# A change to a kernel

A Trainium2 kernel in Tile for eight cores. Each change is traced through the code before it is run; then its result is given, and at the end why.

## The inputs

From the reference program:

~~~python
D_MODEL = 2048
BATCH = 1
SEQ = 512
DEPTH = 1
CHUNK = 64
Q_BLOCK = 128
D_MIX = D_MODEL
HGRN_WIDTH = D_MIX // 2
HGRN_DK = 128
HGRN_HEADS = HGRN_WIDTH // HGRN_DK
HGRN_DV = HGRN_WIDTH // HGRN_HEADS
FOX_WIDTH = D_MIX - HGRN_WIDTH
FOX_HEAD_DIM = 128
FOX_HEADS = FOX_WIDTH // FOX_HEAD_DIM
D_FF = ((8 * D_MODEL // 3 + 255) // 256) * 256
CONV_WIDTH = 3
EPS = 1e-6
FOX_GATE_BIAS_OFFSET = 2.0
IN_SIZES = (HGRN_HEADS * HGRN_DK, HGRN_HEADS * HGRN_DK, HGRN_WIDTH, HGRN_WIDTH,
            FOX_WIDTH, FOX_WIDTH, FOX_WIDTH, FOX_HEADS)
D_IN = sum(IN_SIZES)
kernel_name = "hymba_hgrn2_fox_convffn_block"
_drawn_inputs = setup_float32
def setup_float32(seed: int = 0) -> dict:
    key = jax.random.key(0)
    ks = jax.random.split(key, 16)
    nrm = lambda k, shape, s: jax.random.normal(k, shape, jnp.float32) * s
    return {
        'x': nrm(ks[0], (BATCH, SEQ, D_MODEL), 1.0),
        'norm1_gain': 1.0 + nrm(ks[1], (DEPTH, D_MODEL), 0.02),
        'w_in': nrm(ks[2], (DEPTH, D_MODEL, D_IN), D_MODEL ** -0.5),
        'hgrn_lb_param': nrm(ks[3], (DEPTH + 1, HGRN_HEADS * HGRN_DK), 0.5),
        'hgrn_norm_gain': 1.0 + nrm(ks[4], (DEPTH, HGRN_DV), 0.02),
        'fox_gate_bias': FOX_GATE_BIAS_OFFSET + nrm(ks[5], (DEPTH, FOX_HEADS), 0.1),
        'w_out': nrm(ks[6], (DEPTH, D_MIX, D_MODEL), D_MIX ** -0.5),
        'norm2_gain': 1.0 + nrm(ks[7], (DEPTH, D_MODEL), 0.02),
        'w_ffn_gate': nrm(ks[8], (DEPTH, D_MODEL, D_FF), D_MODEL ** -0.5),
        'w_ffn_up': nrm(ks[9], (DEPTH, D_MODEL, D_FF), D_MODEL ** -0.5),
        'ffn_conv_w': nrm(ks[10], (DEPTH, CONV_WIDTH, D_FF), CONV_WIDTH ** -0.5),
        'ffn_conv_b': nrm(ks[11], (DEPTH, D_FF), 0.02),
        'w_ffn_down': nrm(ks[12], (DEPTH, D_FF, D_MODEL), D_FF ** -0.5),
        'final_norm_gain': 1.0 + nrm(ks[13], (D_MODEL,), 0.02),
    }
def setup_float32(seed=0):
    import zlib
    import numpy as np
    out = dict(_drawn_inputs(seed))
    spreads = {}
    factors = {'norm1_gain': 2.73,
     'hgrn_norm_gain': 6.597,
     'fox_gate_bias': 3.868,
     'norm2_gain': 4.107,
     'ffn_conv_b': 6.111,
     'final_norm_gain': 2.776}
    for name, (base, spread) in spreads.items():
        noise = np.random.default_rng([zlib.crc32(name.encode()), seed]).standard_normal(out[name].shape)
        drawn = base * np.exp(spread * noise) if base else spread * noise
        out[name] = __import__('jax').numpy.asarray(drawn.astype(out[name].dtype))
    for name, factor in factors.items():
        out[name] = (out[name] * factor).astype(out[name].dtype)
    return out
def setup_inputs():
    return {k: jnp.asarray(v).astype(jnp.bfloat16) for k, v in setup_float32(0).items()}
~~~

## The kernel

This version passes the check below. Parts that the changes do not touch are left out, as marked.

~~~python
from concourse import mybir
import concourse.bass as bass
BF = mybir.dt.bfloat16
F32 = mybir.dt.float32
Alu = mybir.AluOpType
Act = mybir.ActivationFunctionType
AX = mybir.AxisListType
GROUPS = [list(range(8))]
EPS = 1e-6
BIG = float(2 ** 60)
def input_shard_spec():
    S = ("core_a", "core_b", "hbm")
    return {
        "norm1_gain": (None, "hbm"),
        "hgrn_lb_param": (None, S),
        "fox_gate_bias": (None, S),
        "w_out": (None, None, S),
        "norm2_gain": (None, S),
        "w_ffn_gate": (None, None, S),
        "w_ffn_up": (None, None, S),
        "ffn_conv_w": (None, None, S),
        "ffn_conv_b": (None, S),
# ... lines 23 to 25 left out
def kernel(tc, ins, outs):
# ... lines 27 to 34 left out
    with main_stack:
# ... lines 36 to 41 left out
        PSB = {"pj": 3, "hgA": 1, "hgB": 1, "po": 1, "ps": 1, "pv": 1}
        def bank(tag, name):
            return psE.tile([128, 512], F32, name=name, tag=tag, bufs=PSB[tag])
        def bankh(tag, name):
            return psE.tile([128, 1024], BF, name=name, tag=tag, bufs=PSB[tag])
        def big(name):
            return psA.tile([128, 512], F32, name=name, tag="big", bufs=5)
        def small(name):
            return psA.tile([128, 512], F32, name=name, tag="small", bufs=3)
        ident = cst.tile([128, 128], BF, name="ident")
        identf = cst.tile([128, 128], F32, name="identf")
        onesf = cst.tile([128, 128], F32, name="onesf")
        onesb = cst.tile([128, 128], BF, name="onesb")
        nto = cst.tile([128, 256], BF, name="nto")
        negm = cst.tile([128, 128], BF, name="negm")
        hmask = cst.tile([128, 128], BF, name="hmask")
        rmask = cst.tile([128, 512], F32, name="rmask")
        epst = cst.tile([128, 1], F32, name="epst")
# ... lines 60 to 67 left out
        pool.affine_select(out=nto[:, 0:128], in_=nto[:, 0:128], pattern=[[1, 128]], compare_op=Alu.is_ge,
                           fill=0.0, base=0, channel_multiplier=-1)
        pool.memset(negm[:], 0.0)
        pool.affine_select(out=negm[:], in_=negm[:], pattern=[[-1, 128]], compare_op=Alu.is_ge,
                           fill=-1e30, base=0, channel_multiplier=1)
        pool.affine_select(out=hmask[:], in_=onesb[:], pattern=[[1, 128]], compare_op=Alu.is_ge,
                           fill=0.0, base=0, channel_multiplier=-1)
        pool.memset(hmask[0:64, 64:128], 0.0)
        pool.memset(rmask[:], 1.0)
        pool.memset(rmask[:].rearrange("p (n c) -> p n c", c=64)[:, :, 0:1], 0.0)
        prm1 = cst.tile([8, 128], BF, name="prm1")
        prm2 = cst.tile([8, 128], BF, name="prm2")
        convr = cst.tile([4, 704], BF, name="convr")
        fbias = cst.tile([128, 1], BF, name="fbias")
        fgain = cst.tile([128, 256], BF, name="fgain")
        act.preload_act_table_set("natural_log_exp_and_others")
        def load_params():
            act.dma_start(out=prm1[:], in_=ins["norm1_gain"][0].rearrange("(k p) -> k p", p=128))
        def load_params2():
            act.dma_start(out=prm2[2:4, :], in_=ins["hgrn_lb_param"][:, :])
            act.dma_start(out=prm2[4:5, :], in_=ins["hgrn_norm_gain"][:, :])
            act.dma_start(out=prm2[0:2, :], in_=ins["norm2_gain"][0].rearrange("(k p) -> k p", p=128))
            with nc.allow_non_contiguous_dma("scalar broadcast"):
                act.dma_start(out=fbias[:], in_=ins["fox_gate_bias"][0].partition_broadcast(128))
        x = ins["x"][0]
        w_in = ins["w_in"][0]
        xs = early.tile([128, 2048], BF, name="xs")
        hsend = [early.tile([128, 512 + 2 * q], BF, name="hsend%d" % q) for q in range(2)]
        hT = [early.tile([128, 8, 512 + 2 * q], BF, name="hT%d" % q) for q in range(2)]
        recv1 = [early.tile([128, 8, 512], BF, name="recv1_%d" % h) for h in range(2)]
        recv2 = [wp.tile([128, 8, 516], BF, name="recv2_%d" % h) for h in range(2)]
        OFF = {"qa": 0, "f": 1024, "ia": 2048, "g": 3072, "qb": 4096, "kb": 5120, "vb": 6144, "fb": 7168}
        wt = {c: early.tile([128, 16, 128], BF, name="w_" + c) for c in ("f", "qa", "kb", "qb", "g")}
        wia = early.tile([128, 16, 129], BF, name="wia")
        wvb = early.tile([128, 16, 128], BF, name="wvb")
        w_out_sb = early.tile([128, 16, 256], BF, name="w_out_sb")
        xo = early.tile([128, 4, 256], BF, name="xo")
        def load_w(dst, c, n=128):
            idx = bass.ds(pid + OFF[c], 1) if n == 1 else bass.ds(pid * 128 + OFF[c], 128)
            return sp.dma_start(out=dst, in_=w_in[:, idx].rearrange("(k p) f -> p k f", p=128))
        def load_wk(dst, c, k0, n):
            return sp.dma_start(out=dst[:, k0:k0 + n, 0:128], in_=w_in[128 * k0:128 * (k0 + n), bass.ds(
                pid * 128 + OFF[c], 128)].rearrange("(k p) f -> p k f", p=128))
# ... lines 111 to 120 left out
        load_params2()
        ppid = pool.partition_id()
        pool.tensor_copy(wia[:, :, 128:129], fball[:, :, bass.ds(ppid, 1)])
        def load_f2(after):
            pace([load_wk(wia, "ia", k, 4) for k in (0, 8)] + [load_wk(wt["f"], "f", k, 4) for k in (4, 12)], after)
# ... lines 126 to 146 left out
        def load_u8(*after):
            ld = sp.dma_start(out=wu[:, 8:16, 0:256], in_=u_in[:, 8:16, 0:256])
            for a in after:
                pace([ld], a)
        def load_mid(after):
            loads = [sp.dma_start(out=wg[:, 0:8, 256:640], in_=g_in[:, 0:8, 256:640]),
                     sp.dma_start(out=wu[:, 0:8, 256:640], in_=u_in[:, 0:8, 256:640])]
            pace(loads, after)
        def pace(loads, after):
            dep = mybir.DependencyInfo(mybir.DependencyClass.Sync, mybir.DependencyReason.DATA)
            for ld in loads:
                tc.add_manual_dep(ld.ins, after.ins.name, dep, reason="keep the exchange ahead of the loads")
        wg = wp.tile([128, 16, 640], BF, name="wg")
        wu = wp.tile([128, 16, 640], BF, name="wu")
        wgu = wp.tile([128, 16, 128], BF, name="wgu")
        wdt = wp.tile([128, 4, 256], BF, name="wdt")
# ... lines 163 to 165 left out
        def load_rest(after):
            loads = []
            loads.append(sp.dma_start(out=wg[:, 8:16, 256:640], in_=g_in[:, 8:16, 256:640]))
            loads.append(sp.dma_start(out=wu[:, 8:16, 256:640], in_=u_in[:, 8:16, 256:640]))
            for par in range(2):
                loads.append(sp.dma_start(out=wdt[64 * par:64 * par + 64, :, :],
                                          in_=d_in.rearrange("(a two q) f -> two q a f", two=2, q=704)[par, 640:704]))
            loads.append(sp.dma_start(out=fgain[:], in_=ins["final_norm_gain"][:].partition_broadcast(128)))
            pace(loads, after)
        def load_wd(r):
            return sp.dma_start(out=wd[:, r], in_=d_in[r * 704:r * 704 + 640, :].rearrange("(j p) f -> p j f", p=128))
        rsb = early.tile([128, 512], F32, name="rsb")
        rcol = cst.tile([128, 4], F32, name="rcol")
        kT = cst.tile([128, 512], BF, name="kT")
        vtm = cst.tile([128, 4, 256], BF, name="vtm")
        negc = cst.tile([128, 512], F32, name="negc")
        zf = cst.tile([128, 4], F32, name="zf")
        x1T = cst.tile([128, 2, 512], BF, name="x1T")
        aT = cst.tile([128, 6, 514], BF, name="aT")
        rs2b = [cst.tile([128, 256], F32, name="rs2b%d" % h) for h in range(2)]
        send1 = [cst.tile([128, 512], BF, name="send1_%d" % h) for h in range(2)]
        send2 = [cst.tile([128, 516], BF, name="send2_%d" % h) for h in range(2)]
        send3 = [cst.tile([128, 6, 256], BF, name="send3_%d" % h) for h in range(2)]
        send4 = [cst.tile([128, 258 if b < 3 else (194, 66)[b - 3]], BF, name="send4_%d" % b) for b in range(5)]
        prmc = cst.tile([128, 24], F32, name="prmc")
# ... lines 191 to 193 left out
        fbf = cst.tile([128, 1], F32, name="fbf")
        lbt = cst.tile([128, 8], F32, name="lbt")
        lb2 = cst.tile([128, 2], F32, name="lb2")
        lb, oml = lb2[:, 0:1], lb2[:, 1:2]
        convc = cst.tile([128, 6, 4], F32, name="convc")
        def prep_gain1():
            pp = bankh("ps", "pp1")
            pe.transpose(pp[:, 0:8], prm1[:], ident[0:8, 0:8])
            dve.tensor_copy(prmc[:, 0:8], pp[:, 0:8])
        def prep_lb():
            pp = bankh("ps", "pp2")
            pe.transpose(pp[:, 16:24], prm2[:], ident[0:8, 0:8])
            yield
            dve.tensor_copy(prmc[:, 16:21], pp[:, 16:21])
            dve.tensor_copy(fbf[:], fbias[:])
            dve.tensor_tensor(out=lbt[:, 0:1], in0=prmc[:, 18:19], in1=prmc[:, 19:20], op=Alu.max)
            dve.tensor_tensor(out=lbt[:, 1:2], in0=prmc[:, 18:19], in1=lbt[:, 0:1], op=Alu.subtract)
            dve.tensor_tensor(out=lbt[:, 2:3], in0=prmc[:, 19:20], in1=lbt[:, 0:1], op=Alu.subtract)
            act.activation(lbt[:, 3:5], lbt[:, 1:3], Act.Exp)
            yield
            dve.tensor_tensor(out=lbt[:, 5:6], in0=lbt[:, 3:4], in1=lbt[:, 4:5], op=Alu.add)
            dve.reciprocal(lbt[:, 6:7], lbt[:, 5:6])
            dve.tensor_tensor(out=lb2[:, 0:1], in0=lbt[:, 3:4], in1=lbt[:, 6:7], op=Alu.mult)
            dve.tensor_tensor(out=lb2[:, 1:2], in0=lbt[:, 4:5], in1=lbt[:, 6:7], op=Alu.mult)
        def prep_conv():
            convp = small("convp")[:].bitcast(BF)
            for j in range(6):
                n = 128 if j < 5 else 64
                pe.transpose(convp[0:n, 4 * j:4 * j + 4], convr[:, 128 * j:128 * j + n], ident[0:4, 0:4])
            dve.tensor_copy(convc[:, 0:5, :], convp[:, 0:20].rearrange("p (j c) -> p j c", c=4))
            dve.tensor_copy(convc[0:64, 5, :], convp[0:64, 20:24])
        def rstd_cols(dst, src, n):
            lnv = sc.tile([128, 2], F32, name="lnv", tag="lnv", bufs=2)
            act.activation(lnv[:], src, Act.Ln, bias=epst[:], scale=1.0 / n)
            act.activation(dst, lnv[:], Act.Exp, scale=-0.5)
        def diag(cols):
            dgs = []
            for i in range(2):
                dg = sc.tile([128, 128], F32, name="dg", tag="dg", bufs=2)
                dve.tensor_scalar(out=dg[:], in0=identf[:], scalar1=cols[:, i:i + 1], scalar2=None, op0=Alu.mult)
                dgs.append(dg)
            return dgs
        LATE = ("ur", "t", "fe", "fs", "jk")
        def t32(tag, bufs=1):
            return (sc if tag in LATE else early).tile([128, 256], F32, name=tag, tag=tag, bufs=bufs)
        def t16(tag, bufs=1):
            return (sc if tag in LATE else early).tile([128, 256], BF, name=tag, tag=tag, bufs=bufs)
        SCALE = 128.0 ** -0.5
# ... lines 242 to 245 left out
        def step_sides():
            for g in list(sides):
                try:
                    next(g)
                except StopIteration:
                    sides.remove(g)
        def idle(n):
            for _ in range(n):
                yield
        def until(*names):
            while not all(n in flags for n in names):
                yield
        def softsig(e, z):
            act.activation(e[:], z, Act.Exp, scale=-1.0)
            yield
            dve.tensor_scalar(out=e[:], in0=e[:], scalar1=BIG, scalar2=1.0, op0=Alu.min, op1=Alu.add)
            yield
            act.activation(e[:], e[:], Act.Ln)
            act.activation(e[:], e[:], Act.Exp, scale=-1.0)
            yield
        def bank_pj(name, half=False):
            while ctl["live"] >= 3:
                step_sides()
            ctl["live"] += 1
            return bankh("pj", name) if half else bank("pj", name)
        def pre_norm():
            ss = sc.tile([128, 4], F32, name="ss", tag="ss")
# ... lines 273 to 276 left out
            for q in range(2):
                p = bankh("pj", "xt")
                for kk in range(4):
                    o = 512 * q + 128 * kk
                    pe.transpose(p[:, 128 * kk:128 * kk + 128], xs[:, o:o + 128], ident[:])
                first = dve.tensor_tensor(out=hsend[q][:, 0:512].rearrange("p (k t) -> p k t", k=4),
                                          in0=p[:, 0:512].rearrange("p (k t) -> p k t", k=4),
                                          in1=gain1[:, 4 * q:4 * q + 4].unsqueeze(2).to_broadcast([128, 4, 128]),
                                          op=Alu.mult)
                if q == 0:
                    gather(hT[0], hsend[0], 0)
                    load_f2(first)
            dve.tensor_tensor(out=ss[:, 2:3], in0=ss[:, 0:1], in1=ss[:, 1:2], op=Alu.add)
            last = carry(hsend[1][:, 512:514], ss[:, 2:3])
            gather(hT[1], hsend[1], 1)
            return last
        def token_rstd():
            v = hT[1][:, :, 512:514].bitcast(F32).rearrange("p (b two) o -> p two b o", two=2)[:, :, :, 0]
            sq = sc.tile([128, 12], F32, name="sqs", tag="sqs")
            dve.tensor_tensor(out=sq[:, 0:4], in0=v[:, 0], in1=v[:, 1], op=Alu.add)
            act.activation(sq[:, 4:8], sq[:, 0:4], Act.Ln, bias=epst[:], scale=1.0 / 2048.0)
            act.activation(rcol[:], sq[:, 4:8], Act.Exp, scale=-0.5)
            hi = sc.tile([128, 4], BF, name="rhi", tag="rhi")
            dve.tensor_copy(hi[:], rcol[:])
            dve.tensor_tensor(out=sq[:, 8:12], in0=rcol[:], in1=hi[:], op=Alu.subtract)
            for e, r in ((0, hi), (1, sq[:, 8:12])):
                rdg = early.tile([128, 512], BF, name="rdg", tag="PT", bufs=2)
                st["rdg%d" % e] = rdg
                dve.tensor_tensor(out=rdg[:].rearrange("p (b t) -> p b t", b=4),
                                  in0=r[:, :].unsqueeze(2).to_broadcast([128, 4, 128]),
                                  in1=ident[:].unsqueeze(1).to_broadcast([128, 4, 128]), op=Alu.mult)
        def bcast_rstd():
            p = bank("ps", "prs")
            for e in range(2):
                pe.matmul(p[:], lhsT=onesb[:], rhs=st["rdg%d" % e][:], start=(e == 0), stop=(e == 1))
            act.copy(rsb[:, 0:256], p[:, 0:256])
            dve.tensor_copy(rsb[:, 256:512], p[:, 256:512])
            flags.add("rs")
        def keep_warm(n):
            p = bank("ps", "warm")
            for _ in range(n):
                pe.matmul(p[:], lhsT=ident[:], rhs=xs[:, 0:512], start=True, stop=True)
        def hTk(k, t0, t1):
            q, kk = (k % 8) // 4, k % 4
            v = hT[q][:, :, 0:512].rearrange("p (b two) (k t) -> p two k b t", two=2, k=4)[:, k // 8, kk]
            if t1 - t0 == 128:
                return v[:, t0 // 128, :]
            return v[:, t0 // 128:t1 // 128, :]
        KORD = [0, 1, 2, 3, 8, 9, 10, 11, 4, 5, 6, 7, 12, 13, 14, 15]
        def mm_fm(p, c, t0, t1, k0, k1, done):
            n = t1 - t0
            for i in range(k0, k1):
                k = KORD[i]
                pe.matmul(p[:, 0:n], lhsT=wt[c][:, k, :], rhs=hTk(k, t0, t1), start=(i == 0), stop=(i == 15))
                if (i + 1) % (1024 // n) == 0:
                    if i == 15:
                        st[done] = p
                        flags.add(done)
                    step_sides()
        def proj_fm(c):
            mm_fm(bank_pj("p_" + c), c, 0, 512, 0, 16, c)
        def proj_g(h):
            mm_fm(bank_pj("p_g"), "g", 256 * h, 256 * h + 256, 0, 16, "g%d" % h)
        def proj_ia(kh):
            if kh == 0:
                ctl["live"] += 1
                st["ia"] = [bank("pv", "p_ia"), bank("pj", "p_ia2")]
            for b in range(4):
                p = st["ia"][b // 2]
                pb = p[:, 129 * (b % 2):129 * (b % 2) + 129]
                for i in range(8):
                    pe.matmul(pb, lhsT=hTk(KORD[8 * kh + i], 128 * b, 128 * b + 128), rhs=wia[:, KORD[8 * kh + i], :],
                              start=(kh == 0 and i == 0 and b % 2 == 0), stop=(kh == 1 and i == 7),
                              skip_group_check=True)
                if kh and b % 2:
                    for i in range(2):
                        act.activation(vtm[:, b - 1 + i, 0:128], p[:, 129 * i:129 * i + 128], Act.Copy,
                                       scale=rcol[:, b - 1 + i:b + i])
                        act.activation(zf[:, b - 1 + i:b + i], p[:, 129 * i + 128:129 * i + 129],
                                       Act.Identity, scale=rcol[:, b - 1 + i:b + i], bias=fbf[:])
                    flags.add("ia%d" % (b // 2))
                step_sides()
            if kh:
                ctl["live"] -= 1
        def proj_vb(h):
            for b in (2 * h, 2 * h + 1):
                p = bank_pj("p_vb")
                for k in range(16):
                    pe.matmul(p[:, 0:128], lhsT=hTk(k, 128 * b, 128 * b + 128), rhs=wvb[:, k, :],
                              start=(k == 0), stop=(k == 15))
                    if k == 7:
                        step_sides()
                act.activation(vtm[:, b, 128:256], p[:, 0:128], Act.Copy, scale=rcol[:, b:b + 1])
                ctl["live"] -= 1
                if b % 2:
                    flags.add("vb%d" % h)
                step_sides()
        def chain_hg():
            yield from until("f", "rs")
            z = early.tile([128, 512], F32, name="z")
            dve.tensor_tensor(out=z[:], in0=st["f"][:], in1=rsb[:], op=Alu.mult)
            ctl["live"] -= 1
            yield
            yield from softsig(z, z[:])
            yield from until("qa")
            dve.scalar_tensor_tensor(out=st["qa"][:], in0=st["qa"][:], scalar=SCALE, in1=rsb[:], op0=Alu.mult,
                                     op1=Alu.mult)
            yield
            f = early.tile([128, 512], F32, name="f")
            dve.tensor_scalar(out=f[:], in0=z[:], scalar1=oml, scalar2=lb, op0=Alu.mult, op1=Alu.add)
            yield
            act.activation(z[:], f[:], Act.Ln)
            yield
            b = early.tile([128, 512], F32, name="b")
            dve.tensor_tensor_scan(out=b[:], data0=rmask[:], data1=z[:], initial=0.0, op0=Alu.mult, op1=Alu.add)
            dve.tensor_scalar(out=f[:], in0=f[:], scalar1=-1.0, scalar2=1.0, op0=Alu.mult, op1=Alu.add)
            yield from idle(2)
            eb = early.tile([128, 512], F32, name="eb")
            act.activation(z[:], b[:], Act.Exp, scale=-1.0)
            act.activation(eb[:], b[:], Act.Exp)
            yield
            yield
            kd = early.tile([128, 512], BF, name="kd")
            dve.tensor_tensor(out=kd[:], in0=f[:], in1=z[:], op=Alu.mult)
            st["z"] = z
            yield
            qd = early.tile([128, 512], BF, name="qd")
# ... lines 404 to 406 left out
            ke = early.tile([128, 512], BF, name="ke")
            eb8 = eb[:].rearrange("p (n c) -> p n c", c=64)
            dve.tensor_tensor(out=ke[:].rearrange("p (n c) -> p n c", c=64),
                              in0=kd[:].rearrange("p (n c) -> p n c", c=64),
                              in1=eb8[:, :, 63:64].to_broadcast([128, 8, 64]), op=Alu.mult)
            yield from idle(7)
            for h in range(2):
                hgA = bank("hgA", "hgA")
# ... lines 415 to 420 left out
                for i in range(2):
                    g = slice(256 * h + 128 * i, 256 * h + 128 * i + 128)
                    pe.transpose(pkv[:, 512 + 128 * i:512 + 128 * i + 128], ke[:, g], ident[:])
                yield
                at = t16("at", 2)
                dve.tensor_tensor(out=at[:].rearrange("p (i c) -> p i c", i=2),
                                  in0=hgA[:, 0:256].rearrange("p (i c) -> p i c", i=2),
                                  in1=hmask[:].unsqueeze(1).to_broadcast([128, 2, 128]), op=Alu.mult)
                keT = t16("keT", 2)
                act.copy(keT[:], pkv[:, 512:768])
                yield from until("ia%d" % h)
                yield from idle(2)
                pus = [hgA[:, 256:512], hgB[:, 0:256]]
                for n in range(4):
# ... lines 435 to 438 left out
                if h:
                    yield from until("hg0")
                po = bank("po", "po")
                for i in range(2):
# ... lines 443 to 445 left out
                for n in range(4):
                    S = ctl["S"]
# ... lines 448 to 451 left out
                    S2 = early.tile([128, 128], BF, name="S", tag="S", bufs=3)
# ... lines 453 to 455 left out
                    else:
                        dve.scalar_tensor_tensor(out=S2[:], in0=S[:], scalar=eb[:, c0 + 63:c0 + 64], in1=u,
                                                 op0=Alu.mult, op1=Alu.add)
                    ctl["S"] = S2
                    if h == 0 or n < 3:
                        yield from idle(1 + h)
                flags.add("S%d" % h)
                if h:
                    yield from chain_on(h, po)
                else:
                    sides.append(chain_on(h, po))
        def chain_on(h, po):
            osq = t16("keT", 2)
            act.activation(osq[:], po[:, 0:256], Act.Square)
            yield
            yield
            pe.matmul(po[:, 256:512], lhsT=onesb[:], rhs=osq[:], start=True, stop=True, skip_group_check=True)
            yield
            ro = t32("ro", 2)
            act.activation(ro[:], po[:, 256:512], Act.Ln, bias=epst[:], scale=1.0 / 128.0)
            act.activation(ro[:], ro[:], Act.Exp, scale=-0.5)
            yield
            dve.tensor_tensor(out=ro[:], in0=po[:, 0:256], in1=ro[:], op=Alu.mult)
            st["on%d" % h] = ro
            flags.add("hg%d" % h)
        def chain_fc(h):
            yield from until("ia%d" % h, *(["fc0"] if h else []))
            yield
            zz = zf[:, 2 * h:2 * h + 2]
            la = sc.tile([128, 2], F32, name="la", tag="la")
            lm = sc.tile([128, 2], F32, name="lm", tag="lm")
            dve.tensor_scalar(out=lm[:], in0=zz, scalar1=0.0, scalar2=None, op0=Alu.min)
            dve.scalar_tensor_tensor(out=la[:], in0=lm[:], scalar=2.0, in1=zz, op0=Alu.mult, op1=Alu.subtract)
            yield
            act.activation(la[:], la[:], Act.Exp)
            act.activation(la[:], la[:], Act.Ln, bias=1.0)
            yield
            lhi = sc.tile([128, 2], BF, name="lhi", tag="lhi")
            lhf = sc.tile([128, 2], F32, name="lhf", tag="lhf")
            dve.tensor_tensor(out=lm[:], in0=lm[:], in1=la[:], op=Alu.subtract)
            dve.tensor_copy(lhi[:], lm[:])
            dve.tensor_copy(lhf[:], lhi[:])
            dve.tensor_tensor(out=lm[:], in0=lm[:], in1=lhf[:], op=Alu.subtract)
            yield
            lfb = early.tile([128, 2, 2, 128], BF, name="lfb", tag="lfb")
            for i in range(2):
                dve.tensor_scalar(out=lfb[:, i, 0, :], in0=onesb[:], scalar1=lhf[:, i:i + 1], scalar2=None, op0=Alu.mult)
                dve.tensor_scalar(out=lfb[:, i, 1, :], in0=onesb[:], scalar1=lm[:, i:i + 1], scalar2=None, op0=Alu.mult)
                yield
            yield from idle(5)
            pc = bank("ps", "pc")
            for q in range(2):
                pe.matmul(pc[:, 0:256], lhsT=lfb[:, 0, q, :], rhs=nto[:], start=(q == 0), stop=False,
                          skip_group_check=True)
            for q in range(2):
                pe.matmul(pc[:, 128:256], lhsT=lfb[:, 1, q, :], rhs=nto[:, 0:128], start=False, stop=(q == 1),
                          skip_group_check=True)
            if h == 0:
                dve.tensor_copy(negc[:, 0:256], pc[:, 0:256])
            else:
                dve.tensor_scalar(out=negc[:, 256:512], in0=pc[:, 0:256], scalar1=negc[:, 255:256], scalar2=None,
                                  op0=Alu.add)
            yield
            flags.add("fc%d" % h)
        def chain_fk():
            yield from until("kb")
            dve.tensor_tensor(out=kT[:], in0=st["kb"][:], in1=rsb[:], op=Alu.mult)
            ctl["live"] -= 1
            flags.add("kT")
        def chain_fq():
            yield from until("qb")
            qT = early.tile([128, 512], BF, name="qT")
            dve.scalar_tensor_tensor(out=qT[:], in0=st["qb"][:], scalar=SCALE, in1=rsb[:], op0=Alu.mult, op1=Alu.mult)
            ctl["live"] -= 1
            st["qT"] = qT
            flags.add("qT")
        def chain_fx():
            cur = {}
            for t in range(5):
                if t < 4:
                    yield from until("qT", "kT", "fc%d" % (t // 2))
                    if t == 0:
                        yield
                    K = 128 * (t + 1)
                    ps = bank("ps", "ps")
                    pe.matmul(ps[:, 0:K], lhsT=st["qT"][:, 128 * t:128 * t + 128], rhs=kT[:, 0:K], start=True,
                              stop=False, skip_group_check=True)
                    pe.matmul(ps[:, K - 128:K], lhsT=ident[:], rhs=negm[:], start=False, stop=True,
                              skip_group_check=True)
                yield
                if t < 4:
                    s = early.tile([128, 512], F32, name="s", tag="s", bufs=2)
                    mx = sc.tile([128, 4], F32, name="mx", tag="mx", bufs=4)
                    dve.tensor_tensor_reduce(out=s[:, 0:K], in0=ps[:, 0:K], in1=negc[:, 0:K], scale=1.0,
                                             scalar=-3e38, op0=Alu.add, op1=Alu.max, accum_out=mx[:, 0:1])
                    dve.tensor_scalar(out=mx[:, 1:2], in0=mx[:, 0:1], scalar1=-1.0, scalar2=None, op0=Alu.mult)
                    cur[t] = (s, mx)
                if t > 0:
                    _, mp = cur[t - 1]
                    P = xs[:, 512 * t - 512:512 * t - 512 + 128 * t]
                    dve.reciprocal(mp[:, 3:4], mp[:, 2:3])
                    dve.tensor_scalar(out=P, in0=P, scalar1=mp[:, 3:4], scalar2=None, op0=Alu.mult)
                    flags.add("P%d" % (t - 1))
                yield
                if t < 4:
                    act.activation(xs[:, 512 * t:512 * t + K], s[:, 0:K], Act.Exp, bias=mx[:, 1:2],
                                   accum_out=mx[:, 2:3])
        def chain_pv(h):
            yield from until("P%d" % (2 * h + 1), *(["S1"] if h else []))
            if h:
                yield
# ... lines 567 to 569 left out
            for i in range(2):
# ... lines 571 to 573 left out
                for j in range(bq + 1):
                    pe.transpose(pt[:, o + 128 * j:o + 128 * j + 128], xs[:, 512 * bq + 128 * j:512 * bq + 128 * j + 128],
                                 ident[:])
            yield
            if h:
                for i in range(2):
                    w = 128 * (3 + i)
                    PT = early.tile([128, 512], BF, name="PT", tag="PT", bufs=2)
# ... lines 582 to 584 left out
            else:
                PT = early.tile([128, 512], BF, name="PT", tag="PT", bufs=2)
                act.copy(PT[:, 0:384], pvs[0][:].bitcast(BF)[:, 0:384])
                PTs = [PT[:, 0:128], PT[:, 128:384]]
                yield
            yield from until("vb%d" % h)
            for i in range(2):
                bq = 2 * h + i
# ... lines 593 to 597 left out
            if h:
                dve.tensor_copy(send1[h][:, 384:512], pvs[1][:, 384:512])
                act.copy(send1[h][:, 256:384], pvs[0][:, 256:384])
            else:
                ctl["pv0"] = act.copy(send1[h][:, 256:512], pvs[0][:, 256:512])
            flags.add("pv%d" % h)
        def chain_g(h):
            yield from until("g%d" % h)
            zg = st["z"][:, 256 * h:256 * h + 256]
            dve.tensor_tensor(out=zg, in0=st["g%d" % h][:, 0:256], in1=rsb[:, 256 * h:256 * h + 256], op=Alu.mult)
            ctl["live"] -= 1
            yield
            sgg = t32("sgg", 2)
            yield from softsig(sgg, zg)
            dve.scalar_tensor_tensor(out=sgg[:], in0=zg, scalar=ngain, in1=sgg[:], op0=Alu.mult, op1=Alu.mult)
            yield from until("hg%d" % h)
            last = dve.tensor_tensor(out=send1[h][:, 0:256], in0=st["on%d" % h][:], in1=sgg[:], op=Alu.mult)
            yield from until("pv%d" % h)
            gather(recv1[h], send1[h], 2 + h)
            if h == 0:
                load_u8(ctl["pv0"], last)
        def carry(dst, src):
            return dve.tensor_scalar(out=dst.bitcast(mybir.dt.uint32), in0=src.bitcast(mybir.dt.uint32),
                                     scalar1=0xFFFFFF7F, scalar2=None, op0=Alu.bitwise_and)
        def stage_w(h, mid=None):
            sq = early.tile([128, 512], BF, name="sq", tag="PT", bufs=2)
            for m in range(2):
                p = big("pw")
                for i in range(2):
                    pe.matmul(p[:, 128 * i:128 * i + 128], lhsT=xo[:, 2 * h + i, 128 * m:128 * m + 128], rhs=ident[:],
                              start=(i == 0), stop=False, skip_group_check=True)
                for r in range(8):
# ... lines 630 to 635 left out
                if m == 0:
                    dve.tensor_scalar(out=send2[h][:, 0:256], in0=p[:, 0:256], scalar1=gain2[:, 0:1],
                                      scalar2=None, op0=Alu.mult)
                act.activation(sq[:, 256 * m:256 * m + 256], p[:, 0:256], Act.Square)
                if m == 1:
                    dve.tensor_scalar(out=send2[h][:, 256:512], in0=p[:, 0:256], scalar1=gain2[:, 1:2],
                                      scalar2=None, op0=Alu.mult)
                act.copy(x1T[:, m, 256 * h:256 * h + 256], p[:, 0:256])
            def finish():
                pq = small("pss")
                for i in range(2):
                    for m in range(2):
                        pe.matmul(pq[:, i:i + 1], lhsT=sq[:, 256 * m + 128 * i:256 * m + 128 * i + 128],
                                  rhs=onesb[:, 0:1], start=(m == 0), stop=(m == 1), skip_group_check=True)
                last = carry(send2[h][:, 512:516], pq[:, 0:2])
                gather(recv2[h], send2[h], 4 + h)
                if h == 0:
                    load_mid(last)
                return last
            return finish
        def norm2_a(h):
            tot = sc.tile([128, 2], F32, name="tot", tag="tot", bufs=2)
            dve.tensor_reduce(out=tot[:], in_=recv2[h][:, :, 512:516].bitcast(F32).rearrange("p r i -> p i r"),
                              axis=AX.X, op=Alu.add)
            rc = sc.tile([128, 2], F32, name="rc", tag="rc", bufs=2)
            rstd_cols(rc[:], tot[:], 2048.0)
            return diag(rc)
        def norm2_b(h, dgs):
            p = small("bc")
            for i in range(2):
                pe.matmul(p[:, 128 * i:128 * i + 128], lhsT=onesf[:], rhs=dgs[i][:], start=True, stop=True)
            act.copy(rs2b[h][:], p[:, 0:256])
        def ffn_tile(h, j, mid=None, early_hook=None):
            n = 128 if j < 5 else 64
            xg = recv2[h]
            p = big("pf")
            if j < 5:
                for q, w in ((0, wg), (1, wu)):
# ... lines 674 to 692 left out
            dve.tensor_scalar(out=t[0:n, :], in0=aT[0:n, j, o:o + 256], scalar1=convc[0:n, j, 0:1],
                              scalar2=convc[0:n, j, 3:4], op0=Alu.mult, op1=Alu.add)
            dve.scalar_tensor_tensor(out=t[0:n, :], in0=aT[0:n, j, o + 1:o + 257], scalar=convc[0:n, j, 1:2],
                                     in1=t[0:n, :], op0=Alu.mult, op1=Alu.add)
            dve.scalar_tensor_tensor(out=t[0:n, :], in0=aT[0:n, j, o + 2:o + 258], scalar=convc[0:n, j, 2:3],
                                     in1=t[0:n, :], op0=Alu.mult, op1=Alu.add)
            e = t32("fe", 2)
            act.activation(e[0:n, :], t[0:n, :], Act.Exp, scale=-1.0)
            dve.tensor_scalar(out=e[0:n, :], in0=e[0:n, :], scalar1=BIG, scalar2=1.0, op0=Alu.min, op1=Alu.add)
            act.activation(e[0:n, :], e[0:n, :], Act.Ln)
            s = t16("fs", 2)
            act.activation(s[0:n, :], e[0:n, :], Act.Exp, scale=-1.0)
            dve.tensor_tensor(out=t[0:n, :], in0=t[0:n, :], in1=ur[0:n, :], op=Alu.mult)
            dve.tensor_tensor(out=send3[h][0:n, j, :], in0=t[0:n, :], in1=s[0:n, :], op=Alu.mult)
        PIECES = [(5,), (0, 1), (2, 3), (4,)]
        manual = ExitStack()
        manual.enter_context(tc.manual_schedule(engines={mybir.EngineType.PE, mybir.EngineType.DVE,
                                                         mybir.EngineType.Activation}))
        with tc.collective(replica_groups=GROUPS, shared_outs=[t[:] for t in hT + recv1 + recv2], sems=6) as cc:
            def gather(dst, src, i):
                n = cc.remote_dma_broadcast_einops(dst[:], src[:], remote_sem=cc.sems[i], repeat="R p f -> S p R f")
                cc.wait_inc(cc.sems[i], n, acquire=[dst[:]])
            prep_gain1()
            load_attn(pre_norm())
            keep_warm(7)
            pf, pqa = bank_pj("p_f"), bank_pj("p_qa")
            mm_fm(pf, "f", 0, 512, 0, 8, "f")
            for _ in prep_lb():
                pass
            dve.memset(aT[:, :, 0:2], 0.0)
            mm_fm(pqa, "qa", 0, 512, 0, 8, "qa")
            proj_ia(0)
            token_rstd()
            mm_fm(pf, "f", 0, 512, 8, 16, "f")
            bcast_rstd()
            sides.append(chain_hg())
            mm_fm(pqa, "qa", 0, 512, 8, 16, "qa")
            sides.append(chain_fc(0))
            sides.append(chain_fc(1))
            proj_ia(1)
            sides.append(chain_fk())
            proj_fm("kb")
            sides.append(chain_fq())
            sides.append(chain_fx())
            proj_fm("qb")
            sides.insert(0, chain_pv(0))
            sides.append(chain_pv(1))
            for h in range(2):
                sides.append(chain_g(h))
                proj_g(h)
                proj_vb(h)
            n = 0
            while sides:
                step_sides()
                n += 1
                assert n < 1000, flags
            ps_stack.close()
# ... lines 750 to 754 left out
            def hook():
                ctl["carry1"] = fin1()
                load_rest(ctl["carry1"])
                rcs[0] = norm2_a(0)
# ... lines 759 to 761 left out
        wd = late.tile([128, 8, 5, 256], BF, name="wd")
        pace([load_wd(r) for r in range(8)], ctl["carry1"])
        recv3 = [[late.tile([128, 8, 256 * len(pc)], BF, name="recv3_%d_%d" % (h, i)) for i, pc in enumerate(PIECES)]
                 for h in range(2)]
        recv4 = [late.tile([128, 8, 258 if b < 3 else (194, 66)[b - 3]], BF, name="recv4_%d" % b) for b in range(5)]
        tails = [late.tile([128, 4, 256], BF, name="tail%d" % h) for h in range(2)]
        with tc.collective(replica_groups=GROUPS,
# ... lines 769 to 784 left out
            def tail_copy(h):
                v = recv3[h][0][0:64].rearrange("p (a two) t -> p two a t", two=2)
                for q in range(2):
                    dve.tensor_copy(tails[h][64 * q:64 * q + 64], v[:, q])
            def down(b):
                h, i = b // 2, b % 2
                p = big("pd")
                for m in range(2):
                    pe.matmul(p[:, 128 * m:128 * m + 128], lhsT=x1T[:, m, 128 * b:128 * b + 128], rhs=ident[:],
                              start=(m == 0), stop=False, skip_group_check=True)
                down_acc(p[:, 0:256], h, i, 0, 256)
                return p
            def down_acc(p, h, i, c0, c1):
                for a in range(4):
                    pe.matmul(p, lhsT=tails[h][:, a, 128 * i:128 * i + 128], rhs=wdt[:, a, c0:c1],
                              start=False, stop=False, skip_group_check=True)
                for q in (1, 2, 3):
                    for jj, j in enumerate(PIECES[q]):
                        for r in range(8):
                            pe.matmul(p, lhsT=recv3[h][q][:, r, 256 * jj + 128 * i:256 * jj + 128 * i + 128],
                                      rhs=wd[:, r, j, c0:c1], start=False, stop=(j == 4 and r == 7),
                                      skip_group_check=True)
            def send_out(b, dst, src):
                sem = cc.sems[8 + b]
                n = cc.remote_dma_broadcast_einops(dst[:], src[:], remote_sem=sem, repeat="R p f -> S p R f")
                cc.wait_inc(sem, n, acquire=[dst[:]])
            def final_a(b, p):
                jk = t16("jk")
                fss = sc.tile([128, 1], F32, name="fss", tag="fss", bufs=2)
                act.activation(jk[:], p[:, 0:256], Act.Square, accum_out=fss[:])
                dve.tensor_tensor(out=send4[b][:, 0:256], in0=p[:, 0:256], in1=fgain[:], op=Alu.mult)
                last = carry(send4[b][:, 256:258], fss[:])
                send_out(b, recv4[b], send4[b])
                return last
            def last_block():
                b = 3
                jk = t16("jk")
                fs = sc.tile([128, 4], F32, name="fs4", tag="fs4")
                rs = sc.tile([128, 1], F32, name="frs", tag="frs", bufs=2)
                W = (192, 64)
                def column_sum(m):
                    dve.tensor_reduce(out=fs[:, m:m + 1], in_=recv4[b + m][:, :, W[m]:W[m] + 2].bitcast(F32)[:, :, 0],
                                      axis=AX.X, op=Alu.add)
                for m in range(2):
                    p = big("pd")
                    n = W[m]
                    for c0, c1 in (((0, 128), (128, 192)), ((192, 256),))[m]:
                        pe.matmul(p[:, c0 - 192 * m:c1 - 192 * m], lhsT=x1T[:, c0 // 128, 128 * b:128 * b + 128],
                                  rhs=ident[:, c0 % 128:c0 % 128 + c1 - c0], start=(c0 in (0, 192)), stop=False,
                                  skip_group_check=True)
                    down_acc(p[:, 0:n], 1, 1, 192 * m, 192 * m + n)
                    if m == 0:
                        st2 = final_b(2)
                    fss = sc.tile([128, 1], F32, name="fss", tag="fss", bufs=2)
# ... lines 839 to 845 left out
                dve.tensor_scalar(out=fs[:, 2:3], in0=fs[:, 0:1], scalar1=1.0 / 2048.0, scalar2=EPS, op0=Alu.mult,
                                  op1=Alu.add)
                column_sum(1)
                act.activation(fs[:, 3:4], fs[:, 1:2], Act.Ln, bias=fs[:, 2:3], scale=1.0 / 2048.0)
                act.activation(rs[:], fs[:, 3:4], Act.Exp, scale=-0.5)
                o = late.tile([128, 2048], BF, name="o", tag="o", bufs=2)
                ov = o[:].rearrange("p (r f) -> p r f", r=8)
                def scaled(eng, m, r0, r1):
                    dst = ov[:, r0:r1, 192 * m:192 * m + W[m]]
                    src = recv4[b + m][:, r0:r1, 0:W[m]]
                    if eng is act:
                        act.activation(dst, src, Act.Copy, scale=rs[:])
                    else:
                        eng.tensor_scalar(out=dst, in0=src, scalar1=rs[:], scalar2=None, op0=Alu.mult)
                def stored(r0, r1):
                    sp.dma_start(out=out[0, 128 * b:128 * b + 128, 256 * r0:256 * r1], in_=o[:, 256 * r0:256 * r1])
                scaled(pool, 1, 5, 8)
                scaled(act, 0, 5, 8)
                for r0, r1 in ((0, 2), (2, 5)):
# ... lines 865 to 868 left out
            def final_b(b):
                tot = sc.tile([128, 2], F32, name="ftot", tag="ftot", bufs=2)
                dve.tensor_reduce(out=tot[:, 0:1], in_=recv4[b][:, :, 256:258].bitcast(F32)[:, :, 0], axis=AX.X,
                                  op=Alu.add)
                act.activation(tot[:, 1:2], tot[:, 0:1], Act.Ln, bias=epst[:], scale=1.0 / 2048.0)
                rs = sc.tile([128, 1], F32, name="frs", tag="frs", bufs=2)
                act.activation(rs[:], tot[:, 1:2], Act.Exp, scale=-0.5)
                o = late.tile([128, 2048], BF, name="o", tag="o", bufs=2)
                ov = o[:].rearrange("p (r f) -> p r f", r=8)
                act.activation(ov[:, 5:8], recv4[b][:, 5:8, 0:256], Act.Copy, scale=rs[:])
                dve.tensor_scalar(out=ov[:, 0:5], in0=recv4[b][:, 0:5, 0:256], scalar1=rs[:], scalar2=None,
                                  op0=Alu.mult)
                return sp.dma_start(out=out[0, 128 * b:128 * b + 128, :], in_=o[:])
            def n2a():
                rcs[1] = norm2_a(1)
# ... lines 884 to 894 left out
~~~

## The check

Each version is built for the chip and then run in the instruction-level simulator with its race detector on. The run must end, and the outputs must be finite and agree with the reference within bounds. A version can fail by a data race, a semaphore race, a deadlock, NaN or inf, wrong values, a read of memory that it has not written, or a refusal by the build. The simulator fills memory that was never written with NaN and refuses most reads of bytes that still belong to an earlier tile. Tile gives a tile its slot at its first write; tiles of one tag take their slots in the order in which the code first writes them, while other ready work may be reordered; a deadlock over slots is found when the kernel is built.

## Change 1, to the kernel above

~~~diff
--- before.py
+++ after.py
@@ -298,19 +298,19 @@
             act.activation(rcol[:], sq[:, 4:8], Act.Exp, scale=-0.5)
             hi = sc.tile([128, 4], BF, name="rhi", tag="rhi")
             dve.tensor_copy(hi[:], rcol[:])
+            dve.tensor_copy(sq[:, 4:8], hi[:])
             dve.tensor_tensor(out=sq[:, 8:12], in0=rcol[:], in1=hi[:], op=Alu.subtract)
-            for e, r in ((0, hi), (1, sq[:, 8:12])):
+            for e in range(2):
                 rdg = early.tile([128, 512], BF, name="rdg", tag="PT", bufs=2)
                 st["rdg%d" % e] = rdg
-                dve.tensor_tensor(out=rdg[:].rearrange("p (b t) -> p b t", b=4),
-                                  in0=r[:, :].unsqueeze(2).to_broadcast([128, 4, 128]),
-                                  in1=ident[:].unsqueeze(1).to_broadcast([128, 4, 128]), op=Alu.mult)
+                for b in range(4):
+                    dve.tensor_scalar(out=rdg[:, 128 * b:128 * b + 128], in0=ident[:],
+                                      scalar1=sq[:, 4 + 4 * e + b:5 + 4 * e + b], scalar2=None, op0=Alu.mult)
         def bcast_rstd():
             p = bank("ps", "prs")
             for e in range(2):
                 pe.matmul(p[:], lhsT=onesb[:], rhs=st["rdg%d" % e][:], start=(e == 0), stop=(e == 1))
-            act.copy(rsb[:, 0:256], p[:, 0:256])
-            dve.tensor_copy(rsb[:, 256:512], p[:, 256:512])
+            act.copy(rsb[:], p[:])
             flags.add("rs")
         def keep_warm(n):
             p = bank("ps", "warm")
@@ -376,8 +376,12 @@
             z = early.tile([128, 512], F32, name="z")
             dve.tensor_tensor(out=z[:], in0=st["f"][:], in1=rsb[:], op=Alu.mult)
             ctl["live"] -= 1
-            yield
-            yield from softsig(z, z[:])
+            act.activation(z[:], z[:], Act.Exp, scale=-1.0)
+            yield
+            dve.tensor_scalar(out=z[:], in0=z[:], scalar1=BIG, scalar2=1.0, op0=Alu.min, op1=Alu.add)
+            act.activation(z[:], z[:], Act.Ln)
+            act.activation(z[:], z[:], Act.Exp, scale=-1.0)
+            yield
             yield from until("qa")
             dve.scalar_tensor_tensor(out=st["qa"][:], in0=st["qa"][:], scalar=SCALE, in1=rsb[:], op0=Alu.mult,
                                      op1=Alu.mult)
@@ -484,23 +488,23 @@
             zz = zf[:, 2 * h:2 * h + 2]
             la = sc.tile([128, 2], F32, name="la", tag="la")
             lm = sc.tile([128, 2], F32, name="lm", tag="lm")
-            dve.tensor_scalar(out=lm[:], in0=zz, scalar1=0.0, scalar2=None, op0=Alu.min)
-            dve.scalar_tensor_tensor(out=la[:], in0=lm[:], scalar=2.0, in1=zz, op0=Alu.mult, op1=Alu.subtract)
+            pool.tensor_scalar(out=lm[:], in0=zz, scalar1=0.0, scalar2=None, op0=Alu.min)
+            pool.scalar_tensor_tensor(out=la[:], in0=lm[:], scalar=2.0, in1=zz, op0=Alu.mult, op1=Alu.subtract)
             yield
             act.activation(la[:], la[:], Act.Exp)
             act.activation(la[:], la[:], Act.Ln, bias=1.0)
             yield
             lhi = sc.tile([128, 2], BF, name="lhi", tag="lhi")
             lhf = sc.tile([128, 2], F32, name="lhf", tag="lhf")
-            dve.tensor_tensor(out=lm[:], in0=lm[:], in1=la[:], op=Alu.subtract)
-            dve.tensor_copy(lhi[:], lm[:])
-            dve.tensor_copy(lhf[:], lhi[:])
-            dve.tensor_tensor(out=lm[:], in0=lm[:], in1=lhf[:], op=Alu.subtract)
+            pool.tensor_tensor(out=lm[:], in0=lm[:], in1=la[:], op=Alu.subtract)
+            pool.tensor_copy(lhi[:], lm[:])
+            pool.tensor_copy(lhf[:], lhi[:])
+            pool.tensor_tensor(out=lm[:], in0=lm[:], in1=lhf[:], op=Alu.subtract)
             yield
             lfb = early.tile([128, 2, 2, 128], BF, name="lfb", tag="lfb")
             for i in range(2):
-                dve.tensor_scalar(out=lfb[:, i, 0, :], in0=onesb[:], scalar1=lhf[:, i:i + 1], scalar2=None, op0=Alu.mult)
-                dve.tensor_scalar(out=lfb[:, i, 1, :], in0=onesb[:], scalar1=lm[:, i:i + 1], scalar2=None, op0=Alu.mult)
+                pool.tensor_scalar(out=lfb[:, i, 0, :], in0=onesb[:], scalar1=lhf[:, i:i + 1], scalar2=None, op0=Alu.mult)
+                pool.tensor_scalar(out=lfb[:, i, 1, :], in0=onesb[:], scalar1=lm[:, i:i + 1], scalar2=None, op0=Alu.mult)
                 yield
             yield from idle(5)
             pc = bank("ps", "pc")
@@ -723,8 +727,9 @@
             mm_fm(pqa, "qa", 0, 512, 0, 8, "qa")
             proj_ia(0)
             token_rstd()
-            mm_fm(pf, "f", 0, 512, 8, 16, "f")
+            mm_fm(pf, "f", 0, 512, 8, 14, "f")
             bcast_rstd()
+            mm_fm(pf, "f", 0, 512, 14, 16, "f")
             sides.append(chain_hg())
             mm_fm(pqa, "qa", 0, 512, 8, 16, "qa")
             sides.append(chain_fc(0))
~~~

### Trace

1. The hunks in diff order.
- `token_rstd`: a new `dve.tensor_copy(sq[:, 4:8], hi[:])`. Two broadcast multiplies become eight `tensor_scalar` writes into `rdg`, tag "PT", bufs 2.
- `bcast_rstd`: the split ACT/DVE copy of bank "ps" becomes one ACT copy of 512 columns into `rsb`.
- `chain_hg`: `softsig(z, z[:])` is written inline with two yields where four stood.
- `chain_fc`: six small operations, plus four writes of `lfb`, move from `dve` to `pool`.
- Main sequence: `mm_fm(pf, ..., 8, 16)` is split at 14, with `bcast_rstd()` between the halves.

2. `sq[:, 4:8]` first holds the Ln result, which `act.activation(rcol[:], sq[:, 4:8], Act.Exp, scale=-0.5)` reads. Could the new copy overwrite it before that read? The copy reads `hi`, and `hi` is `tensor_copy` of `rcol`, which that Exp writes. The chain Exp, hi, copy is a data chain and Tile places its semaphores, so the Ln values are used up before columns 4 to 7 change.

3. The scalar index is `4 + 4 * e + b`. For e=0 and b=0,1,3 it gives columns 4, 5, 7, the high parts. For e=1 it gives 8, 9, 11, the low parts, written by the subtract that remains. The last slice is 11:12 of a 12-column tile. Each is a [128,1] fp32 operand in SBUF. `ident` is bf16 and the output is bf16: hi times 1 is exact, and the low part is rounded to bf16 as in the old multiply. Four blocks of 128 fill all 512 columns of `rdg`, so the matmul reads nothing unwritten.

4. Same-engine reads after writes: `sq[:, 4:8]` and `sq[:, 8:12]` are written by DVE and read right after as scalars. The Trainium skill's VectorE page warns that a statistic used as the next operation's scalar can be stale without a semaphore. These are accesses to a tile, and Tile tracks RAW on tiles and emits the wait. `manual_schedule` fixes order; the kernel has no hand-written wait in these places, so the hazard is Tile's to cover.

5. `bcast_rstd`: `act.copy(rsb[:], p[:])` reads 512 fp32, which is 2 KiB, one bank, and writes a [128, 512] F32 tile. All of `rsb` is written by one instruction ahead of `flags.add("rs")`. One reader of the bank replaces two, so a conflict between ACT and DVE on it cannot occur.

6. The split of `mm_fm`: is group "f" broken by the matmuls on `prs`? `start=(i == 0)` is false for i=8..15, and `stop` is true only at i=15. `pf` has tag "pj" and `prs` has tag "ps", which are different banks, and by the PSUM page a `first_mm` clears only its own bank. The partial sum in `pf` stays intact. At i=15 the second call sets `st["f"]` and the flag; the first call, ending at 13, does not. Steps fall at i=9, 11, 13, 15, with `sides` still empty, so no chain moves.

7. PE order: the `prs` matmuls wait for DVE's `rdg`, and the final two "f" matmuls wait behind them. `rdg` needs only `hT[1]`, gathered earlier, and `rcol`. It does not need `pf`, so there is no cycle. The "ps" slot was last held by `pp2`, whose DVE read was traced in `prep_lb`.

8. `chain_hg`: the four stages remain Exp(-z), min BIG plus 1, Ln, Exp(-). All are in place on `z` and data-dependent across ACT and DVE. `oml` and `lb` come from `prep_lb`, traced before. By hand: step at i=9 writes z and Exp; i=11 writes the rest; i=13 finds "qa" unset; i=15 sets `st["qa"]` before stepping, so the scale of qa is emitted there. The old code reached it one step later. The shift is one step.

9. Could that one step upset a single-slot tag? `po` for h=1 is held by `until("hg0")`. The uses of `vtm` wait on "ia%d". "keT" has two slots: keT0 and keT1, then osq0 in the appended `chain_on(0)`, an order relative within the chain and thus unmoved. Parts of `chain_hg` and `chain_pv` are left out and are not guessed at; what `chain_hg` gives out to others in the printed lines goes through flags.

10. Bank "ps" is shared by `pc` and the `ps` tile of `chain_fx`, whose reader is emitted one step after the matmul. Let s be the step that sets "ia0". `chain_fc(0)` keeps its yields: pc at s+11, flag at s+12. `chain_fc(1)` then emits pc at s+23. kb takes s+3 to s+10 and qb s+11 to s+18, so `chain_fx` writes ps for t=0 at s+19 (read s+20) and t=1 at s+21 (read s+22). The slot is free at s+23. `bank_pj` adds no steps there: after `proj_ia(1)` at most qa's count remains, so kb and qb find fewer than 3 live. The counts are as before.

11. Pool operands: `zf`, `la`, `lm`, `lhi`, `lhf`, `onesb` and `lfb` are all SBUF, and `zf` is written by ACT from PSUM beforehand. The Trainium skill bars GpSimd from PSUM, and no operand here lies there. `tensor_scalar` on Pool with an AP scalar also appears in `scaled(pool, 1, 5, 8)`. The skill has no explicit statement for `scalar_tensor_tensor` on GpSimd, so a small build risk stays. Each operation is within its own partitions, so the warning about another Q7 core's partitions does not apply. The values are the same fp32 arithmetic, with the hi/lo split kept.

12. Pool is not in the manual set. Could a wait of a gather stand on Pool ahead of the `lfb` work and lock the cores? `pc` for h=1 sits in fixed PE order, and `send1[0]` comes from later PE work (`proj_g`, after the qb projection). Should the gather's work sit on Pool, its source depends on PE work behind `pc`, hence on the `lfb` writes; the dependency order places these first on each core. For gathers 0 and 1, the chain needs their data anyway. The single-tag tiles for h=1 start after "fc0", whose matmuls are already traced.

13. No fault was found. The riskiest access is Pool's `lfb` feeding the `pc` matmul in fixed PE order; the tracked tile dependency plus `until("ia%d" % h, *(["fc0"] if h else []))` closes it. The remaining doubt is Pool's acceptance of `scalar_tensor_tensor`. The forecast is a pass.

Verdict before the run: it passes the check (chance of passing: 88 in 100).

### Result

The version was refused by the build.

~~~text
ValueError: I-410: Engine Pool is invalid for TensorScalarPtr instruction. Must be DVE. A scalar_tensor_tensor runs only on the Vector engine (DVE), and the compiler refuses the program. Use nc.vector.scalar_tensor_tensor
~~~

## Why change 1 failed

Another version passed the same check. Against the failing version:

~~~diff
--- before.py
+++ after.py
@@ -489,7 +489,8 @@
             la = sc.tile([128, 2], F32, name="la", tag="la")
             lm = sc.tile([128, 2], F32, name="lm", tag="lm")
             pool.tensor_scalar(out=lm[:], in0=zz, scalar1=0.0, scalar2=None, op0=Alu.min)
-            pool.scalar_tensor_tensor(out=la[:], in0=lm[:], scalar=2.0, in1=zz, op0=Alu.mult, op1=Alu.subtract)
+            pool.tensor_tensor(out=la[:], in0=lm[:], in1=zz, op=Alu.subtract)
+            pool.tensor_tensor(out=la[:], in0=la[:], in1=lm[:], op=Alu.add)
             yield
             act.activation(la[:], la[:], Act.Exp)
             act.activation(la[:], la[:], Act.Ln, bias=1.0)
~~~

`chain_fc` moves its first operations to the Pool engine. One of them is `pool.scalar_tensor_tensor(out=la[:], in0=lm[:], scalar=2.0, in1=zz, op0=Alu.mult, op1=Alu.subtract)`. The message says "Engine Pool is invalid for TensorScalarPtr instruction. Must be DVE" and adds that a `scalar_tensor_tensor` runs only on the Vector engine. The refusal concerns the pairing of instruction and engine, so values, timing and buffers play no part.

The deciding rule comes from the message. The Trainium skill's pages bar GpSimd from PSUM. In the passing kernel the same call stood on `dve`, which is what protected it.

The repair deletes that line and writes two Pool `tensor_tensor` calls: `lm - zz`, then plus `lm`. With `lm = min(zz, 0)` the old form gives `2*lm - zz`. For `zz >= 0` both give `-zz`; for `zz < 0` the repair gives `0 + zz`, and the old form `2*zz - zz`, the same value. So the repair is a cure that keeps the result -|zz|. The other operations moved to Pool stay there in the version that passed, among them `tensor_scalar` with a column as scalar, so those forms are accepted by the build.

On a chip. The build refuses this version, so no program exists and nothing reaches a chip.

The trace in hindsight. Step 11 went wrong. It tested the Pool operands for memory and partitions only ("no operand here lies there") and then wrote that the skill "has no explicit statement for `scalar_tensor_tensor` on GpSimd, so a small build risk stays". That was counted as near-permission, and step 13 turned it into a forecast of a pass. Its support, `scaled(pool, 1, 5, 8)`, vouches only for `tensor_scalar`, a different instruction.

The printed code held a warning: every `scalar_tensor_tensor` in the printed lines of the passing kernel is on `dve`, while `pool` carries `memset`, `affine_select`, `tensor_copy` and `tensor_scalar`. No printed line vouches for the moved form, so it deserved the heaviest weight.

Step 12 left open whether a gather's wait could stand on Pool. By default `cc.wait_inc` executes nothing and holds no engine; later accesses to the buffers in `acquire=` wait. It also named the wrong PE work: by step 10's count `proj_g(0)` is traced at s+19 to s+22, before `pc` for h=1 at s+23. What stands behind `pc` is the second block of `proj_vb(0)`, whose flag "vb0" `chain_pv(0)` awaits before "pv0" lets the gather of `send1[0]` be issued, so the conclusion holds.

Step 9 was wrong that all `chain_hg` gives out goes through flags: `chain_g` reads `st["z"]` after `until("g%d" % h)` alone. That did no harm, since the change only brings `chain_hg` one step earlier. The step counts of steps 8 and 10 hold on a recount.

To carry over. When a change moves operations from `dve` to `pool`, check each instruction kind for its engine separately: a `scalar_tensor_tensor` is Vector-only by the build's rule, even with all operands in SBUF and although `tensor_scalar` is accepted on Pool.
